# A change to a kernel

A Trainium2 kernel in Tile. Each change is traced through the code before it is run; then its result is given, and at the end why.

## The inputs

From the reference program:

~~~python
D_MODEL = 1024
BATCH = 1
SEQ = 512
DEPTH = 1
GRID_W = 64
CTX_LEN = 256
N_MOD = 6
EPS = 1e-6
RW_HEAD_DIM = 64
RW_HEADS = (D_MODEL // 2) // RW_HEAD_DIM
RW_WIDTH = RW_HEADS * RW_HEAD_DIM
RW_DECAY_LORA = 64
RW_AAA_LORA = 64
RW_GATE_LORA = 128
RW_GN_EPS = 1e-5 * RW_HEAD_DIM
CONV_K = 3
HG_KEY_DIM = 64
HG_VAL_DIM = 64
HG_HEADS = (D_MODEL // 2) // HG_VAL_DIM
HG_KWIDTH = HG_HEADS * HG_KEY_DIM
HG_VWIDTH = HG_HEADS * HG_VAL_DIM
HG_CHUNK = 32
D_MIX = RW_WIDTH + HG_VWIDTH
IN_SPLITS = (RW_WIDTH, RW_WIDTH, RW_WIDTH, 2 * RW_DECAY_LORA, 2 * RW_AAA_LORA, RW_GATE_LORA,
             HG_KWIDTH, HG_KWIDTH, HG_KWIDTH, HG_VWIDTH, HG_VWIDTH)
P_IN = sum(IN_SPLITS)
N_EXPERTS = 64
N_GROUPS = 8
TOPK_GROUPS = 4
TOP_K = 8
D_EXPERT = D_MODEL // 4
D_SHARED = D_MODEL // 4
ROUTE_SCALE = 2.5
MOE_BLOCK = 256
kernel_name = 'hybrid_rwkv7_hgrn2_moe_dit_layer'
~~~

The reference program's inputs, by name, type and shape:

~~~text
x: float32 [1, 512, 1024]
c: float32 [1, 1024]
ctx: float32 [1, 256, 1024]
c_ctx: float32 [1024]
w_mod: float32 [1, 1024, 6144]
b_mod: float32 [1, 6144]
norm1_g: float32 [1, 1024]
norm2_g: float32 [1, 1024]
w_in: float32 [1, 1024, 4480]
rw_conv: float32 [1, 3, 3, 1536]
rw_w0: float32 [1, 2, 512]
rw_w2: float32 [1, 2, 64, 512]
rw_a0: float32 [1, 2, 512]
rw_a2: float32 [1, 2, 64, 512]
rw_g2: float32 [1, 128, 512]
rw_k_k: float32 [1, 512]
rw_k_a: float32 [1, 512]
rw_r_k: float32 [1, 8, 64]
rw_lnx_g: float32 [1, 512]
rw_lnx_b: float32 [1, 512]
hg_lb_logits: float32 [2, 2, 512]
hg_norm_g: float32 [1, 64]
w_out: float32 [1, 1024, 1024]
router_w: float32 [1, 1024, 64]
router_b: float32 [1, 64]
exp_w_gate: float32 [1, 64, 1024, 256]
exp_w_up: float32 [1, 64, 1024, 256]
exp_w_down: float32 [1, 64, 256, 1024]
sh_w_gate: float32 [1, 1024, 256]
sh_w_up: float32 [1, 1024, 256]
sh_w_down: float32 [1, 256, 1024]
final_norm_g: float32 [1024]
~~~

## The kernel

This version passes the check below. Parts that the changes do not touch are left out, as marked.

~~~python
import math
from contextlib import ExitStack
import concourse.bass as bass
import concourse.tile as tile
from concourse import mybir
from concourse._compat import with_exitstack
F32 = mybir.dt.float32
FR = mybir.dt.float32r
BF = mybir.dt.bfloat16
I32 = mybir.dt.int32
U8 = mybir.dt.uint8
AF = mybir.ActivationFunctionType
OP = mybir.AluOpType
PSUM = bass.MemoryType.PSUM
D = 1024
SEQ = 512
CTX = 256
NT = SEQ + CTX
# ... lines 19 to 27 stand in the diff
@with_exitstack
def hybrid_layer(ctx, tc, x, c, xctx, c_ctx, w_mod, b_mod, norm1_g, norm2_g, w_in, rw_conv, rw_w0, rw_w2,
                 rw_a0, rw_a2, rw_g2, rw_k_k, rw_k_a, rw_r_k, rw_lnx_g, rw_lnx_b, hg_lb_logits, hg_norm_g,
                 w_out, router_w, router_b, exp_w_gate, exp_w_up, exp_w_down, sh_w_gate, sh_w_up, sh_w_down,
                 final_norm_g, out, dbg=None):
    nc = tc.nc
    act, dve, pool, pe = nc.scalar, nc.vector, nc.gpsimd, nc.tensor
    dbg = dbg or {}
    def bc(ap, shape):
        return ap.to_broadcast(shape)
    def dram2(t, off, dims):
        return bass.AP(tensor=t.tensor, offset=t.offset + off, ap=[list(d) for d in dims])
    const = ctx.enter_context(tc.tile_pool(name="const", bufs=1))
    fa = ExitStack()
    psc = [fa.enter_context(tc.tile_pool(name="psA", bufs=1, space=PSUM))]
    def psb(tag, name):
        return psc[0].tile([128, 512], F32, name=name, tag=tag, bufs=2)
# ... lines 45 to 48 left out
    jp = const.tile([128, 128], I32)
    pool.iota(jp, pattern=[[1, 128]], base=0, channel_multiplier=-1)
    ident = const.tile([128, 128], F32)
    dve.tensor_scalar(ident, jp, 0.0, None, op0=OP.is_equal)
    pidx_i = const.tile([128, 1], I32)
    pool.iota(pidx_i, pattern=[[1, 1]], base=0, channel_multiplier=1)
    pidx = const.tile([128, 1], F32)
    dve.tensor_copy(pidx, pidx_i)
    hm = const.tile([128, 2], F32)
    dve.tensor_scalar(hm[:, 0:1], pidx, 64.0, None, op0=OP.is_lt)
    dve.tensor_scalar(hm[:, 1:2], pidx, 64.0, None, op0=OP.is_ge)
# ... lines 60 to 65 left out
    dve.scalar_tensor_tensor(p64, hm[:, 1:2], -64.0, pidx, op0=OP.mult, op1=OP.add)
    col_i = const.tile([128, 64], I32)
# ... lines 68 to 76 left out
    for d in range(2):
        m = mk1
        if d == 0:
            dve.tensor_scalar(m[:, 0:64], colf, p64, None, op0=OP.is_gt)
            dve.tensor_scalar(m[:, 64:128], colf, p64, None, op0=OP.is_ge)
        else:
            for q0, pp in ((0, rp64), (64, p64)):
                s = slice(q0, q0 + 64)
                dve.tensor_scalar(m[s, 0:64], colf[s], pp[s], None, op0=OP.is_gt)
# ... lines 86 to 94 left out
    for d in range(2):
# ... lines 96 to 104 left out
        hgm.append(m)
    vr = const.tile([128, 128], F32, tag="rows")
# ... lines 107 to 124 left out
    pe.transpose(p[:, 0:128], vr, ident)
    dve.tensor_copy(vc, p[:, 0:128])
    cvr = const.tile([128, 128], F32, tag="rows")
# ... lines 128 to 133 left out
    pe.transpose(p[:, 0:128], cvr, ident)
    act.activation(cv, p[:, 0:128], AF.Copy)
# ... lines 136 to 142 left out
    for l in range(2):
        dve.tensor_tensor(lv[:, :, :, 1 + l], l3[:, :, l, :], lv[:, :, :, 0], OP.subtract)
# ... lines 145 to 161 left out
    dve.tensor_scalar(p32[:, 0:1], pidx, 32.0, None, op0=OP.is_ge)
    for q in (64.0, 96.0):
        dve.tensor_scalar(p32[:, 1:2], pidx, q, None, op0=OP.is_ge)
        dve.tensor_tensor(p32[:, 0:1], p32[:, 0:1], p32[:, 1:2], OP.add)
    dve.scalar_tensor_tensor(p32[:, 1:2], p32[:, 0:1], -32.0, pidx, op0=OP.mult, op1=OP.add)
# ... lines 167 to 171 left out
    dram = ctx.enter_context(tc.tile_pool(name="dram", bufs=1, space=bass.MemoryType.DRAM))
    def dt(name, shape):
        return dram.tile(list(shape), F32, name=name)
    WCT = {False: 64, True: 128}
    PKW = {lat: 256 + 6 * w + 128 for lat, w in WCT.items()}
    KT_d = {j: dt(f"kt{j}", (128, NT)) for j in range(4)}
    RT_d = {j: dt(f"rt{j}", (128, SEQ)) for j in range(4)}
    VT_d = {j: dt(f"vt{j}", (128, NT)) for j in range(4)}
    PK_d = {(j, lat): dt(f"pk{j}_{int(lat)}", (NCH - NCC if lat else NCC, 128, PKW[lat]))
            for j in range(4) for lat in (False, True)}
    VR_d = {j: dt(f"vr{j}", (NT, 128)) for j in range(4)}
    BN_d = {j: dt(f"bn{j}", (128, SEQ)) for j in range(4)}
    GT_d = {j: dt(f"gt{j}", (128, SEQ)) for j in range(4)}
    MR_d = dt("modrow", (1, 4 * D))
    H2_d = dt("h2", (SEQ, D))
    X1_d = dt("x1", (SEQ, D))
    ACC = dt("acc", (SEQ + 128, D))
    TB = dram.tile([64 * CAP, 4], F32, name="tb")
    fy = ExitStack()
    pers = fy.enter_context(tc.tile_pool(name="pers", bufs=1, side="right"))
    y_rw = pers.tile([128, 4, SEQ], F32)
    y_hg = pers.tile([128, 4, SEQ], F32)
    fw = ExitStack()
    rwc = fw.enter_context(tc.tile_pool(name="rwc", bufs=1, side="right"))
    PC = rwc.tile([128, 4, 2, NCH], F32)
    fh = ExitStack()
    hp = fh.enter_context(tc.tile_pool(name="hp", bufs=1))
    hTh = hp.tile([128, 8, NT], FR)
    hTl = hp.tile([128, 8, NT], FR)
    wp = fh.enter_context(tc.tile_pool(name="wp", bufs=2, reuse_waits="tile"))
    modc = const.tile([128, 16, 2], F32)
    with ExitStack() as es:
        mp = es.enter_context(tc.tile_pool(name="mp", bufs=2))
        xp = es.enter_context(tc.tile_pool(name="xp", bufs=6))
        hT = mp.tile([128, 8, NT], F32, name="hT", bufs=1)
        xts = []
        for t in range(6):
            src = xctx if t < 2 else x
            r0 = t if t < 2 else t - 2
            xt = xp.tile([128, D], F32, name="xt")
            nc.sync.dma_start(xt, dram2(src, r0 * 128 * D, [[D, 128], [1, D]]))
            xts.append(xt)
        ssx = const.tile([128, 6, 2], F32)
        for t in range(6):
            sq = xp.tile([128, D], F32, name="sq", bufs=2)
            act.activation(sq, xts[t], AF.Square, accum_out=ssx[:, t, 0:1])
# ... lines 218 to 221 left out
            for h in range(2):
                pt = prw("p_xt")
                for q in range(4):
                    kt = h * 4 + q
                    pe.transpose(pt[:, q * 128:q * 128 + 128], xts[t][:, kt * 128:kt * 128 + 128], ident)
                act.activation(hT[:, h * 4:h * 4 + 4, t * 128:t * 128 + 128],
                               pt.rearrange("p (q n) -> p q n", q=4), AF.Copy)
        pc = prw("p_modc")
        for m in range(4):
            pm = pmm("p_mod")
            for h in range(2):
                wm = mp.tile([128, 4, 512], F32, name="wm", bufs=3)
                nc.sync.dma_start(wm, dram2(w_mod, m * 512 + h * 512 * 6144, [[6144, 128], [128 * 6144, 4], [1, 512]]))
                for kt in (0, 2, 1, 3):
                    g = 2 * h + kt // 2
                    pe.matmul(pm[32 * g:32 * g + 32, :], sil[:, 4 * h + kt, :], wm[:, kt, :], start=(kt % 2 == 0),
                              stop=(kt % 2 == 1))
            mr = mp.tile([128, 512], F32, name="mr")
            act.activation(mr, pm, AF.Copy)
# ... lines 241 to 247 left out
                                 op0=OP.add, op1=OP.mult)
        for kt in range(8):
            for r, s in ((0, slice(CTX, NT)), (1, slice(0, CTX))):
                sc1, sh1 = modc[:, 8 + kt, r:r + 1], modc[:, kt, r:r + 1]
                act.activation(hTh[:, kt, s], hT[:, kt, s], AF.Identity, scale=sc1, bias=sh1)
                dve.tensor_scalar(hT[:, kt, s], hT[:, kt, s], sc1, sh1, op0=OP.mult, op1=OP.add)
            dve.tensor_tensor(hTl[:, kt], hT[:, kt], hTh[:, kt].bitcast(F32), OP.subtract)
    with tc.tile_pool(name="dfl", bufs=1, side="right", reuse_waits="tile") as dp:
        NR = 64 * CAP // 128
        ri = dp.tile([128, NR], I32)
        pool.iota(ri, pattern=[[1, NR]], base=0, channel_multiplier=NR)
        dve.tensor_scalar(ri, ri, 127, None, op0=OP.bitwise_and)
        dfl = dp.tile([128, NR, 4], F32)
        pool.memset(dfl, 0.0)
        dve.tensor_scalar(dfl[:, :, 2], ri, float(SEQ), None, op0=OP.add)
# ... lines 263 to 270 stand in the diff
    def wsplit():
        m = mseq[len(wsp)]
        w = wp.tile([128, 8, 128], F32, name="w_raw", bufs=3)
        nc.sync.dma_start(w, dram2(w_in, m * 128, [[4480, 128], [128 * 4480, 8], [1, 128]]))
        wh = wp.tile([128, 8, 128], FR, name="w_hi")
        wl = wp.tile([128, 8, 128], FR, name="w_lo")
        act.activation(wh, w, AF.Copy)
        dve.tensor_tensor(wl, w, wh.bitcast(F32), OP.subtract)
        wsp.append((m, wh, wl))
    pn_ = [0]
    def proj(m, with_ctx):
        i = pn_[0]
        pn_[0] += 1
        while len(wsp) < min(i + 2, len(mseq)):
            wsplit()
        assert wsp[i][0] == m
        _, wh, wl = wsp[i]
        out_ = []
        for nm, s in (("p_lat", slice(CTX, NT)), ("p_ctx", slice(0, CTX)))[:1 + with_ctx]:
            p = pmm(nm)
            for kt in range(8):
                o = p[:, 0:s.stop - s.start]
                pe.matmul(o, wh[:, kt, :], hTh[:, kt, s], start=(kt == 0), stop=False)
                pe.matmul(o, wl[:, kt, :], hTh[:, kt, s], start=False, stop=False)
                pe.matmul(o, wh[:, kt, :], hTl[:, kt, s], start=False, stop=(kt == 7))
            out_.append(o)
        return out_ if with_ctx else (out_[0], None)
    def evac(dst, pl, pc_, func=AF.Copy):
        act.activation(dst[:, CTX:], pl, func)
        if pc_ is not None:
            act.activation(dst[:, 0:CTX], pc_, func)
# ... lines 302 to 313 left out
    def tok_major(src, dst, alloc):
        for g0, g1 in ((0, 4), (4, 6)):
            pt = alloc("p_tok")
            for g in range(g0, g1):
                pe.transpose(pt[:, (g - g0) * 128:(g - g0) * 128 + 128], src[:, g * 128:g * 128 + 128], ident)
            act.activation(dst[:, g0:g1].rearrange("p g v -> p (g v)"), pt[:, 0:(g1 - g0) * 128], AF.Copy)
    def hgrn_pair(j):
        NG6 = NT // 128
        hq = hqs[j % 2]
        qg = hq.tile([128, 2, SEQ], F32, name="qg")
        for i, m, sc_ in ((0, 15 + j, 0.125), (1, 31 + j, 1.0)):
            pl, _ = proj(m, False)
            act.activation(qg[:, i], pl, AF.Sigmoid)
            dve.scalar_tensor_tensor(qg[:, i], pl, sc_, qg[:, i], op0=OP.mult, op1=OP.mult)
        qs, gs = qg[:, 0], qg[:, 1]
        Vt = hq.tile([128, NG6, 128], F32, name="Vt")
        pl, pcx = proj(27 + j, True)
        iT = hq.tile([128, NT], F32, name="iT")
        evac(iT, pl, pcx)
# ... lines 333 to 335 left out
        for d in range(2):
            ck = hq.tile([128, 2, NT], F32, name="ck")
            pl, pcx = proj(19 + 4 * d + j, True)
# ... lines 339 to 341 left out
            for s_, pp_ in ((slice(CTX, NT), pl), (slice(0, CTX), pcx)):
                act.activation(sp[:, s_], pp_, AF.Sigmoid)
                act.activation(ck[:, 1, s_], pp_, AF.Sigmoid, scale=-1.0)
            act.activation(sp, sp, AF.Ln, scale=olb, bias=lbc)
# ... lines 346 to 355 left out
            dve.tensor_tensor(e1, cl, bc(cum[:, 8:24, mid:mid + 1], [128, 16, 32]), OP.subtract)
            k0 = hq.tile([128, 16, 32], F32, name="k0")
            act.activation(k0, e1, AF.Exp, scale=-1.0)
# ... lines 359 to 367 left out
            dve.tensor_tensor(ke, bc(cum[:, :, end:end + 1], [128, 24, 32]), cum, OP.subtract)
# ... lines 369 to 372 left out
            pre = hq.tile([128, NG6, 4], F32, name="pre")
            suf = hq.tile([128, NG6, 4], F32, name="suf")
            Dg = hq.tile([128, NG6], F32, name="Dg")
            pool.memset(pre[:, :, o4[0]:o4[0] + 1], 1.0)
            pool.memset(suf[:, :, o4[3]:o4[3] + 1], 1.0)
            for a in range(3):
                u, v_ = o4[a], o4[a + 1]
                dve.tensor_tensor(pre[:, :, v_], pre[:, :, u], D4[:, :, u], OP.mult)
# ... lines 381 to 384 left out
            dve.tensor_tensor(q3, qe, bc(pre[:, 2:].rearrange("p g n -> p (g n)")[:, :, None], [128, 16, 32]), OP.mult)
# ... lines 386 to 401 left out
            kr_ = slice(32 * ksec, 32 * ksec + 64)
            e1_ = e1.rearrange("p a b -> p (a b)")
            for g in (0, 2):
                for h in range(2):
                    r = slice(64 * h, 64 * h + 64)
# ... lines 407 to 409 left out
                    p2 = pa[:, 384:512].rearrange("p (g i) -> p g i", g=2)
                    for i in range(2):
                        gs_ = slice((g + i) * 128, (g + i) * 128 + 128)
# ... lines 413 to 415 left out
                        pe.matmul(p2[kr_, i], k2[r, g + i].rearrange("p n b -> p (n b)"),
# ... lines 417 to 419 left out
                    for n in range(2):
                        r0 = 64 * n + 32 * (1 - odd)
                        c0 = 64 * n + 32 * odd
                        act.activation(Pv[r0:r0 + 32, :, c0:c0 + 32], p1[r0:r0 + 32, :, n, :], AF.Copy)
                    c0 = 32 * qsec
                    act.activation(Pv[kr_, :, c0:c0 + 64], p2[kr_], AF.Copy)
# ... lines 426 to 428 left out
            order = [0, 1, 2, 3, 4, 5] if d == 0 else [1, 0, 5, 4, 3, 2]
            st = hq.tile([128, NG6, 128], F32, name="hst")
            pool.memset(st, 0.0)
            for i, g in enumerate(order[:5]):
                pkv = psb('c', "p_kv")
                pe.matmul(pkv[:, 0:128], k3t[:, g, :], Vt[:, g, :], start=True, stop=True)
                nx = order[i + 1]
                for h in range(2):
                    r = slice(64 * h, 64 * h + 64)
# ... lines 438 to 443 left out
            po = psb('c', "p_o")
            for g in range(4):
                s = slice(g * 128, g * 128 + 128)
                pe.matmul(po[:, s], st[:, 2 + g, :], q3[:, s], start=True, stop=False)
                for h in range(2):
                    r = slice(64 * h, 64 * h + 64)
                    pe.matmul(po[r, s], Vt[:, 2 + g, r], Pg[:, g, h, :], start=False, stop=True)
            if d == 0:
                act.activation(y, po, AF.Copy)
            else:
                dve.tensor_tensor(y, y, po, OP.add)
        osq = hq.tile([128, SEQ], F32, name="osq", tag="e1")
        act.activation(osq, y, AF.Square)
# ... lines 457 to 469 left out
    hqs = [fq.enter_context(tc.tile_pool(name="hqa", bufs=1, side="right", reuse_waits="tile"))]
    fv = ExitStack()
    cvp = fv.enter_context(tc.tile_pool(name="cvp", bufs=2, side="right", reuse_waits="tile"))
# ... lines 473 to 490 left out
    def conv(m, dst, with_ctx):
        pl, pcx = proj(m, with_ctx)
        rw_, rc_ = raws[rawn[0] % 2]
        rawn[0] += 1
        k_ = lambda tap: cv[:, tap * 12 + m:tap * 12 + m + 1]
# ... lines 496 to 502 left out
        act.activation(dl, p3, AF.Copy, scale=k_(4))
# ... lines 504 to 519 left out
    def rw_cols(j):
        for m, t, ctx_ in ((4 + j, KT_d, True), (j, RT_d, False), (8 + j, VT_d, True)):
            dst = cvp.tile([128, NT if ctx_ else SEQ], F32, name="cdst")
# ... lines 523 to 527 left out
    st_ = [{} for _ in range(4)]
    def rw_head(j):
# ... lines 530 to 533 left out
        sq = pp.tile([128, NT], F32, name="sqk", tag="b_")
        act.activation(sq, kT, AF.Square, scale=V('kk', j))
# ... lines 536 to 558 left out
        st_[j].update(kT=kT, rT=rT, kk=kk, kds=[])
# ... lines 560 to 592 left out
        act.activation(a_, a_, AF.Identity, scale=V('ka', j), bias=omka[:, j:j + 1])
        yield
        act.activation(cs, cs, AF.Exp, scale=KAPPA)
# ... lines 596 to 602 left out
        for c0, c1 in parts:
# ... lines 604 to 610 left out
        for c0, c1 in parts:
# ... lines 612 to 619 left out
        st_[j][d] = bk, ar
        yield
    def pk(j, lat, f0, f1, rows=slice(0, 128)):
# ... lines 623 to 625 left out
        return bass.AP(tensor=t.tensor, offset=t.offset + rows.start * W + f0,
                       ap=[[W, rows.stop - rows.start], [128 * W, n], [1, f1 - f0]])
    def blk(t, d, q):
        return bass.AP(tensor=t.tensor, offset=t.offset + (d * 2 + q) * NCH * 2 * 1024,
                       ap=[[32, 32], [1024, 2 * NCH], [1, 32]])
    def rw_scores(j, d):
        bk, ar = st_[j][d]
        SA = st_[j]["SA"]
# ... lines 634 to 660 left out
        for n in range(0, NCH, 4):
            pt = psb("s", "p_kb")
# ... lines 663 to 683 left out
    def rw_systems(j):
        SA = st_[j]["SA"]
# ... lines 686 to 710 left out
    def rw_merge(j):
# ... lines 712 to 717 left out
        NH = NCH // 2
# ... lines 719 to 721 left out
        for n0 in (0, NH):
            n1 = n0 + NH
            p1 = psb("s", "p_m1")
            p2 = psb("s", "p_m2")
            nk = NH * 64
# ... lines 727 to 747 left out
    pl, pcx = proj(12, True)
    evac(twd, pl, pcx, AF.Tanh)
    pl, pcx = proj(13, True)
    evac(adt, pl, pcx)
    pl, _ = proj(14, False)
    act.activation(sgd, pl, AF.Sigmoid)
    for j in range(4):
        pg = prw("p_gate")
# ... lines 756 to 759 left out
    def rw_chain(j):
# ... lines 761 to 764 left out
        for n0, n1 in ((0, NCC), (NCC, NCH)):
            for d in range(2):
                c0 = step_chunk(n0, d)
                ap = bass.AP(tensor=v.tensor, offset=v.offset + c0 * 8192, ap=[[128, 64], [8192 - 16384 * d, n1 - n0], [1, 128]])
                ldq.dma_start(Wv[64 - 64 * d:128 - 64 * d, n0:n1, d, :], ap)
        for n in range(NCH):
            cns = [step_chunk(n, d) for d in range(2)]
            lat = n >= NCC
            last = n == NCH - 1
# ... lines 774 to 784 left out
            for d in range(2):
                r = slice(64 * d, 64 * d + 64)
                rv = slice(64 - 64 * d, 128 - 64 * d)
# ... lines 788 to 795 left out
            act.activation(Rs, pR[:, 0:128], AF.Copy)
            pU = psb(tg, "p_u")
            for d in range(2):
                r = slice(64 * d, 64 * d + 64)
# ... lines 800 to 802 left out
                if d == 0:
                    act.activation(W[r, d, :], pU[r, 0:128], AF.Copy)
# ... lines 805 to 807 left out
            if not last:
# ... lines 809 to 814 left out
                for h in range(2):
                    o = slice(64 * h, 64 * h + 64)
# ... lines 817 to 821 left out
            if lat:
# ... lines 823 to 829 left out
                for d in range(2):
                    t0 = (cns[d] - NCC) * 64
                    yv = y_rw[:, j, t0:t0 + 64]
                    if n < NCC + 4:
                        act.activation(yv, pY[:, d * 64:d * 64 + 64], AF.Copy)
# ... lines 835 to 837 left out
            if not last:
                S = Sn
        bon = cp.tile([128, SEQ], F32, name="bon", bufs=1)
# ... lines 841 to 844 left out
        dve.tensor_tensor(y, y, pm, OP.subtract)
        sq = cp.tile([128, SEQ], F32, name="gsq", tag="gte", bufs=1)
        act.activation(sq, y, AF.Square)
        pq = psb(tg, "p_var")
        pe.matmul(pq, bones64, sq, start=True, stop=True)
        dve.tensor_scalar(sq, pq, GN_EPS, None, op0=OP.add)
        act.activation(sq, sq, AF.Sqrt)
        dve.reciprocal(sq, sq)
        dve.tensor_tensor(y, y, sq, OP.mult)
        dve.tensor_scalar(y, y, V('lg', j), V('lb', j), op0=OP.mult, op1=OP.add)
        gt = cp.tile([128, SEQ], F32, name="gte", tag="gte", bufs=1)
# ... lines 856 to 858 left out
    def mod_rows():
        for m in range(4, 12):
            pm = psb("h", "p_mod2")
            for half in range(2):
# ... lines 863 to 865 left out
                for kt in (0, 2, 1, 3):
                    g = 2 * half + kt // 2
                    pe.matmul(pm[32 * g:32 * g + 32, :], sil[:, 4 * half + kt, :], wm[:, kt, :],
                              start=(kt % 2 == 0), stop=(kt % 2 == 1))
            mr = mo.tile([128, 512], F32, name="mr2")
            act.activation(mr, pm, AF.Copy)
# ... lines 872 to 876 left out
            nc.sync.dma_start(MR_d[:, (m - 4) * 512:(m - 3) * 512], br)
            yield
    def out_hg():
        wo = mo.tile([128, 4, D], F32, name="wo1")
        nc.sync.dma_start(wo, dram2(w_out, 512 * D, [[D, 128], [128 * D, 4], [1, D]]))
        g1r = mo.tile([128, D], F32, name="g1r")
        nc.sync.dma_start(g1r, dram2(MR_d, 0, [[0, 128], [1, D]]))
        for t in range(4):
            ts = slice(t * 128, t * 128 + 128)
            xt = mo.tile([128, D], F32, name="xt1", bufs=2)
            nc.sync.dma_start(xt, dram2(x, t * 128 * D, [[D, 128], [1, D]]))
            tp = mo.tile([128, D], F32, name="tp1", bufs=2)
            for n in range(2):
                yield
                po = prw("p_out1")
                for kt in range(4):
                    pe.matmul(po, y_hg[:, kt, ts], wo[:, kt, n * 512:n * 512 + 512], start=(kt == 0), stop=(kt == 3))
                cs_ = slice(n * 512, n * 512 + 512)
                dve.tensor_tensor(tp[:, cs_], po, g1r[:, cs_], OP.mult)
            pool.tensor_tensor(tp, tp, xt, OP.add)
            nc.sync.dma_start(X1_d[ts, :], tp)
    def drain(*gs):
        for g in gs:
            for _ in g:
                pass
    def weave(*gs):
        live = [[iter(g), n] for g, n in gs]
        while live:
            for it in list(live):
                for _ in range(it[1]):
                    if next(it[0], live) is live:
# ... lines 908 to 918 left out
    hqs.append(fq.enter_context(tc.tile_pool(name="hqb", bufs=1, side="right", reuse_waits="tile")))
# ... lines 920 to 923 left out
    pp = fr.enter_context(tc.tile_pool(name="pp", bufs=1, reuse_waits="tile"))
    xa = fr.enter_context(tc.tile_pool(name="xa", bufs=1, reuse_waits="tile"))
    fq.close()
    fz = ExitStack()
    cp = fz.enter_context(tc.tile_pool(name="cp", bufs=2, side="right", reuse_waits="tile"))
    xq = fz.enter_context(tc.tile_pool(name="xq", bufs=1, side="right", reuse_waits="tile"))
# ... lines 930 to 934 left out
    def sa():
        for j in range(4):
            yield from rw_head(j)
            while j >= 2 and not merged[j - 2]:
                yield
            st_[j]["SA"] = xq.tile([128, NCH, 2, 64], F32, name="SA", bufs=2)
            yield from chained(rw_oper(j, 0), rw_scores(j, 0), rw_oper(j, 1), rw_scores(j, 1))
            st_[j]["sc"] = True
    def sb():
        for j in range(4):
            while "sc" not in st_[j]:
# ... lines 946 to 949 left out
    def run():
        nonlocal mo
        m, b, fill, act_, nx = sa(), sb(), None, [], 0
        while True:
            if m and next(m, m) is m:
                m = None
            if b and next(b, b) is b:
                b = None
                fr.close()
                mo = fz.enter_context(tc.tile_pool(name="mo", bufs=1, reuse_waits="tile"))
                fill = chained(mod_rows(), out_hg())
            if fill and next(fill, fill) is fill:
                fill = None
            if len(act_) < 2 and nx < 4 and merged[nx]:
                act_.append(rw_chain(nx))
                nx += 1
            for c in list(act_):
                for _ in range(1 if m else 2):
                    if next(c, c) is c:
                        act_.remove(c)
                        break
            if not (m or b or fill or act_) and nx == 4:
                return
    mo = None
    run()
    fz.close()
    fw.close()
    fa.close()
    if dbg.get('yrw') is not None:
        nc.sync.dma_start(dbg['yrw'], y_rw)
# ... lines 980 to 991 stand in the diff
    ls = fs.enter_context(tc.tile_pool(name="ls", bufs=1, side="right", reuse_waits="tile"))
# ... lines 993 to 998 stand in the diff
    nc.sync.dma_start(wo, dram2(w_out, 0, [[D, 128], [128 * D, 4], [1, D]]))
# ... lines 1000 to 1006 stand in the diff
    bcast_row(n2r, norm2_g, 0, D)
    dve.scalar_tensor_tensor(s2r, s2r, 1.0, n2r, op0=OP.add, op1=OP.mult)
    rw_t = lc.tile([128, 8, 64], F32)
    nc.sync.dma_start(rw_t, dram2(router_w, 0, [[512, 128], [64, 8], [1, 64]]))
    rb_t = lc.tile([128, 64], F32)
    bcast_row(rb_t, router_b, 0, 64)
    shgu = ls.tile([128, 2, 2048], F32)
    nc.sync.dma_start(shgu[:, 0], dram2(sh_w_gate, 0, [[2048, 128], [1, 2048]]))
# ... lines 1015 to 1022 stand in the diff
    tri_i = lc.tile([128, 8, 8], I32)
    pool.iota(tri_i, pattern=[[1, 8], [-1, 8]], base=0, channel_multiplier=0)
    dve.tensor_scalar(trig, tri_i, 0.0, None, op0=OP.is_gt)
    tris = lc.tile([128, 128], BF)
    dve.tensor_scalar(tris, jp, 0.0, None, op0=OP.is_gt)
# ... lines 1028 to 1034 stand in the diff
    scat = []
    def pst(tag, n, name):
        return psc[0].tile([128, 512], F32, name=name, tag=tag, bufs=n)
    def ffn_in(halves, pl):
        pg = pst("gu", 2, "p_gu")
        for kt in range(8):
            for r, lhs, w in halves:
                pe.matmul(pg[r], lhs(kt), w[0][:, :, kt * 256:kt * 256 + 256], start=(kt == 0), stop=(kt == 7))
        return pg
    def ffn_out(pg, halves, pl):
        sl = pl.tile([128, 256], F32, name="sl", bufs=2)
        act.activation(sl, pg[:, 0:256], AF.Silu)
        av = pl.tile([128, 2, 128], F32, name="av", bufs=2)
        dve.tensor_tensor(av.rearrange("s t p -> s p t"), sl.rearrange("s (p t) -> s p t", t=2),
                          pg[:, 256:512].rearrange("s (p t) -> s p t", t=2), OP.mult)
        pt = pst("at", 1, "p_at")
        for t in range(2):
            pe.transpose(pt[:, t * 128:t * 128 + 128], av[:, t, :], ident)
        at = pl.tile([128, 256], F32, name="at", bufs=2)
        act.activation(at, pt[:, 0:256], AF.Copy)
        py = [pst("py", 3, "p_y0"), pst("py", 3, "p_y1")]
        for n in range(2):
            for t in range(2):
                for r, lhs, w in halves:
                    pe.matmul(py[n][r], at[:, t * 128 + r.start:t * 128 + r.stop],
                              w[1][:, t * 1024 + n * 512:t * 1024 + n * 512 + 512], start=(t == 0), stop=(t == 1))
        return py
    for t in range(4):
# ... lines 1063 to 1082 stand in the diff
        nc.sync.dma_start(H2_d[ts, :], h2.rearrange("s k p -> s (k p)"))
        for h in range(2):
            pt = pst("pt", 2, "p_h2")
            for q in range(4):
                pe.transpose(pt[:, q * 128:q * 128 + 128], h2[:, h * 4 + q, :], ident)
            act.activation(h2T[:, h * 4:h * 4 + 4, ts], pt.rearrange("p (q n) -> p q n", q=4), AF.Copy)
        pr = pst("at", 1, "p_rt")
        for kt in range(8):
            pe.matmul(pr[:, 0:64], h2T[:, kt, ts], rw_t[:, kt, :], start=(kt == 0), stop=(kt == 7))
        sc = lw.tile([128, 64], F32, name="sc")
        act.activation(sc, pr[:, 0:64], AF.Sigmoid)
        sv = lw.tile([128, 64], F32, name="sv")
        dve.tensor_tensor(sv, sc, rb_t, OP.add)
        m8 = lw.tile([128, 8, 8], F32, name="m8")
        for g in range(8):
            dve.max(m8[:, g, :], sv[:, g * 8:g * 8 + 8])
        gs = lw.tile([128, 8], F32, name="gs")
        dve.tensor_tensor(gs, m8[:, :, 0], m8[:, :, 1], OP.add)
        c1 = lw.tile([128, 8, 8], F32, name="c1")
        c2 = lw.tile([128, 8, 8], F32, name="c2")
        ga, gb = bc(gs[:, None, :], [128, 8, 8]), bc(gs[:, :, None], [128, 8, 8])
        dve.tensor_tensor(c1, ga, gb, OP.is_gt)
# ... lines 1105 to 1107 left out
        gm = lw.tile([128, 2, 8], F32, name="gm")
        dve.tensor_reduce(gm[:, 1], c1, mybir.AxisListType.X, OP.add)
        dve.tensor_scalar(gm[:, 0], gm[:, 1], 3.5, None, op0=OP.is_lt)
        dve.tensor_scalar(gm[:, 1], gm[:, 0], 1e30, -1e30, op0=OP.mult, op1=OP.add)
        sm = lw.tile([128, 64], F32, name="sm")
# ... lines 1113 to 1115 left out
        t8 = lw.tile([128, 8], F32, name="t8")
        dve.max(t8, sm)
        ix = lw.tile([128, 8], mybir.dt.uint32, name="ix")
        dve.max_index(ix, t8, sm)
        ef = lw.tile([128, 8], F32, name="ef")
        dve.tensor_copy(ef, ix)
        mr_ = lw.tile([128, 64], F32, name="mrep")
        dve.match_replace(mr_, t8, sm, -2e30)
        dve.tensor_tensor(Ms[:, t, :], mr_, sm, OP.not_equal)
        pp_ = pst("at", 1, "p_pos")
# ... lines 1126 to 1128 left out
        pos = lw.tile([128, 64], F32, name="pos")
        dve.tensor_copy(pos, pp_[:, 0:64])
        gj = lw.tile([128, 8], F32, name="gj")
        pj_ = lw.tile([128, 8], F32, name="pj_")
        scr = lw.tile([128, 64], F32, name="scr")
        for k in range(8):
            dve.scalar_tensor_tensor(scr, iota64, ef[:, k:k + 1], pos, op0=OP.is_equal, op1=OP.mult,
                                     accum_out=pj_[:, k:k + 1])
        dve.scalar_tensor_tensor(pj_, ef, float(CAP), pj_, op0=OP.mult, op1=OP.add)
        ti = lw.tile([128, 8], I32, name="ti", bufs=4)
        dve.tensor_copy(ti, pj_)
        for k in range(8):
            dve.scalar_tensor_tensor(scr, iota64, ef[:, k:k + 1], sc, op0=OP.is_equal, op1=OP.mult,
                                     accum_out=gj[:, k:k + 1])
        gsum = lw.tile([128, 1], F32, name="gsum")
        dve.tensor_reduce(gsum, gj, mybir.AxisListType.X, OP.add)
        te = lw.tile([128, 8, 4], F32, name="te", bufs=4)
        dve.tensor_copy(te, bc(tokf[:, t:t + 1][:, :, None], [128, 8, 4]))
        dve.reciprocal(gsum, gsum)
        dve.tensor_scalar(te[:, :, 1], gj, gsum, 2.5, op0=OP.mult, op1=OP.mult)
        for k in range(8):
            st = pool.indirect_dma_start(out=TB, out_offset=bass.IndirectOffsetOnAxis(ap=ti[:, k:k + 1], axis=0),
                                         in_=te[:, k, :], in_offset=None)
            for o in scat:
                tc.declare_no_dep(st.ins, o.ins, reason="rows of the list are distinct")
            scat.append(st)
    LT2 = ls.tile([64, 256, 4], F32)
    nc.sync.dma_start(LT2.rearrange("e s f -> e (s f)"), TB.rearrange("(e s) f -> e (s f)", s=CAP)[:, 0:1024])
    pcn = pst("py", 3, "p_cnt")
    for u in range(4):
        pe.matmul(pcn[:, 0:64], ones, Ms[:, u, :], start=(u == 0), stop=(u == 3))
    for u in range(4):
        pe.matmul(pcn[0:64, 64:65], Ms[:, u, :], ones[:, 0:1], start=(u == 0), stop=(u == 3))
# ... lines 1162 to 1170 stand in the diff
    dve.tensor_reduce(rankc, G, mybir.AxisListType.X, OP.add)
    GT = ls.tile([64, 64], BF)
    dve.tensor_scalar(GT, keyr[0:64], keyc, None, op0=OP.is_lt)
    P = ls.tile([64, 64], F32)
    dve.tensor_scalar(P, iota64[0:64], rankc, None, op0=OP.is_equal)
    prk = pst("py", 3, "p_rank")
    pe.matmul(prk[0:1, 0:64], pidx[0:64], P, start=True, stop=True)
    dve.tensor_copy(esr, prk[0:1, 0:64])
    pcap = pst("py", 3, "p_cap")
# ... lines 1180 to 1189 stand in the diff
    dve.tensor_tensor(cntr, cntr, cap, OP.subtract)
    for q in range(4):
        dve.tensor_scalar(fl[:, q], cntr, 128.0 * q + 0.5, None, op0=OP.is_gt)
        dve.tensor_copy(vl[:, 0, q], iota64)
        dve.scalar_tensor_tensor(vl[:, 1, q], iota64, float(CAP), cap, op0=OP.mult, op1=OP.add)
        if q:
            dve.tensor_scalar(vl[:, 1, q], vl[:, 1, q], 128.0 * q, None, op0=OP.add)
    flf = fl.rearrange("p q e -> p (q e)")
    onesf = ls.tile([128, 256], F32)
    dve.memset(onesf, 1.0)
    dve.tensor_tensor_scan(cu, onesf, flf, 0.0, OP.mult, OP.add)
    dve.tensor_tensor(cu, cu, flf, OP.subtract)
    L2 = ls.tile([128, 3], F32)
    s256 = ls.tile([128, 256], F32)
    for i in range(2):
        vf = vl[:, i].rearrange("p q e -> p (q e)")
        dve.tensor_tensor(vf, vf, flf, OP.mult)
        dve.scalar_tensor_tensor(s256, cu, pidx, vf, op0=OP.is_equal, op1=OP.mult, accum_out=L2[:, i:i + 1])
    dve.tensor_reduce(L2[:, 2:3], flf, mybir.AxisListType.X, OP.add)
    px_ = pst("py", 3, "p_l2")
    pe.transpose(px_[0:3, 0:128], L2, ident)
    L2t = ls.tile([3, 128], I32)
    dve.tensor_copy(L2t, px_[0:3, 0:128])
# ... lines 1213 to 1311 stand in the diff
        o = nc.sync.value_load(xrow[0:1, bass.ds(i + 64, 1)], min_val=0, max_val=63 * CAP + SEQ)
        lx = mw.tile([128, 4], F32, name="lx", bufs=1)
# ... lines 1314 to 1320 stand in the diff
    with tc.For_i(0, nx) as i:
# ... lines 1322 to 1336 stand in the diff
        dve.tensor_scalar(ss[:, 0:1], ss[:, 0:1], 1.0 / D, EPS, op0=OP.mult, op1=OP.add)
        act.activation(ss[:, 1:2], ss[:, 0:1], AF.Sqrt)
        dve.reciprocal(ss[:, 1:2], ss[:, 1:2])
        dve.scalar_tensor_tensor(at, at, ss[:, 1:2], fr, op0=OP.mult, op1=OP.mult)
        nc.sync.dma_start(of[ts, :], at)
    fd.close()
_INS = ['x', 'c', 'ctx', 'c_ctx', 'w_mod', 'b_mod', 'norm1_g', 'norm2_g', 'w_in', 'rw_conv', 'rw_w0', 'rw_w2',
        'rw_a0', 'rw_a2', 'rw_g2', 'rw_k_k', 'rw_k_a', 'rw_r_k', 'rw_lnx_g', 'rw_lnx_b', 'hg_lb_logits',
        'hg_norm_g', 'w_out', 'router_w', 'router_b', 'exp_w_gate', 'exp_w_up', 'exp_w_down', 'sh_w_gate',
        'sh_w_up', 'sh_w_down', 'final_norm_g']
def kernel(**inputs):
    import numpy as np
    import concourse.bacc as bacc
    from concourse.bass_utils import run_bass_kernel_spmd
    nc = bacc.Bacc("TRN2", target_bir_lowering=False, num_devices=1)
    arrays, args = {}, []
    for name in _INS:
        a = np.ascontiguousarray(inputs[name])
        arrays[f"in_{name}_dram"] = a
        args.append(nc.dram_tensor(f"in_{name}_dram", a.shape, mybir.dt.from_np(a.dtype), kind="ExternalInput").ap())
    args.append(nc.dram_tensor("out_0_dram", (1, SEQ, D), F32, kind="ExternalOutput").ap())
# ... lines 1358 to 1361 left out
~~~

## The check

Each version is built for the chip and then run in the instruction-level simulator with its race detector on. The run must end, and the outputs must be finite and agree with the reference within bounds. A version can fail by a data race, a semaphore race, a deadlock, NaN or inf, wrong values, a read of memory that it has not written, or a refusal by the build. The simulator fills memory that was never written with NaN and refuses most reads of bytes that still belong to an earlier tile. Tile gives a tile its slot at its first write; tiles of one tag take their slots in the order in which the code first writes them, while other ready work may be reordered; a deadlock over slots is found when the kernel is built. The race detector takes semaphore waits and drains, with what follows from them, as order. Queue order serves between TensorE's matmuls and transposes, except in the row-tile case below; on another engine it does not order a compute instruction's write after an earlier compute instruction's read, whatever the distance. It also counts as data races, when nothing orders them, two engines on one PSUM bank and 32-partition quadrant, reads included; two matmuls from different row tiles of one tiling mode into one bank and quadrant; and two Pool instructions in which different Q7 cores both read or both write the same 16 partitions, the cores being counted from each operand's start partition. A wait on an engine's compute instruction covers its earlier compute instructions. Most reads of SBUF or PSUM bytes last written under another tensor's name are refused, padding included.

## Change 1, to the kernel above

~~~diff
--- before.py
+++ after.py
@@ -19,9 +19,9 @@
 NCH = NT // 64
 NCC = CTX // 64
 CAP = 640
-LAG = 4
-NWL, NWR = 2, 3
-NBIG, NONE = 6, 32
+NW = 5
+NP = 2
+NONE, NTWO, NFOUR = 32, 22, 8
 KAPPA = math.exp(-0.5)
 EPS = 1e-6
 GN_EPS = 64e-5
@@ -263,8 +263,7 @@
         nc.sync.dma_start(TB.rearrange("(p r) f -> p (r f)", p=128), dfl.rearrange("p r f -> p (r f)"))
         zt = dp.tile([128, D], F32)
         pool.memset(zt, 0.0)
-        for q in range(5):
-            nc.sync.dma_start(ACC[q * 128:(q + 1) * 128, :], zt)
+        nc.sync.dma_start(ACC[SEQ:SEQ + 128, :], zt)
     mseq = [12, 13, 14] + [m for j in range(4) for m in (4 + j, j, 8 + j)]
     mseq += [m for j in range(4) for m in (15 + j, 31 + j, 27 + j, 19 + j, 23 + j)]
     wsp = []
@@ -980,12 +979,18 @@
         nc.sync.dma_start(dbg['yhg'], y_hg)
     psc[0] = ctx.enter_context(tc.tile_pool(name="psC", bufs=1, space=PSUM, reuse_waits="tile"))
     late = ctx.enter_context(tc.tile_pool(name="late", bufs=1, reuse_waits="tile"))
-    x1 = late.tile([128, 4, D], F32)
-    NTWO = (64 - NONE) // 2
-    NBLK = NONE + NBIG + NTWO
+    B2, BP = NONE, NONE + 3
+    BF_ = BP + NTWO // 2
+    BS = BF_ + NFOUR // 4
+    NBLK = BS + NP
+    NSUB = 2 + NTWO // 2
     LI = late.tile([128, NBLK, 2], I32)
-    LI2 = late.tile([64, NTWO], I32)
+    LI2 = late.tile([64, NSUB + 3 * (NFOUR // 4)], I32)
     LG = late.tile([128, NBLK], F32)
+    identr = late.tile([128, 128], FR)
+    dve.tensor_copy(identr, ident)
+    g2r = late.tile([128, D], F32)
+    wl = late
     esr = late.tile([1, 64], I32)
     xrow = late.tile([1, 192], I32)
     fs = ExitStack()
@@ -993,6 +998,14 @@
     fc = ExitStack()
     lc = fc.enter_context(tc.tile_pool(name="lc", bufs=1, reuse_waits="tile"))
     lw = fc.enter_context(tc.tile_pool(name="lw", bufs=2, reuse_waits="tile"))
+    def load(er, pl):
+        nb = NP if pl is wl else NW - NP
+        wgu = pl.tile([128, 2, 2048], F32, name="wgu", bufs=nb)
+        wd = pl.tile([128, 2048], F32, name="wd", bufs=nb)
+        for dst, src in ((wgu[:, 0], exp_w_gate), (wgu[:, 1], exp_w_up), (wd, exp_w_down)):
+            v = src.rearrange("o e a b -> (o e) (a b)")
+            i = nc.sync.dma_start(dst, v[bass.ds(er, 1), :].rearrange("o (p f) -> (o p) f", p=128))
+        return wgu, wd, i.ins
     def bcast_row(dst, t, off, n):
         nc.sync.dma_start(dst, dram2(t, off, [[0, 128], [1, n]]))
     wo = lc.tile([128, 4, D], F32)
@@ -1000,7 +1013,7 @@
     g1r = lc.tile([128, D], F32)
     s2r = lc.tile([128, D], F32)
     sh2r = lc.tile([128, D], F32)
-    n2r = lc.tile([128, D], F32)
+    n2r = lw.tile([128, D], F32, name="n2r", tag="sq2", bufs=2)
     bcast_row(g1r, MR_d, 0, D)
     bcast_row(sh2r, MR_d, D, D)
     bcast_row(s2r, MR_d, 2 * D, D)
@@ -1015,8 +1028,8 @@
     nc.sync.dma_start(shgu[:, 1], dram2(sh_w_up, 0, [[2048, 128], [1, 2048]]))
     shd = ls.tile([128, 2048], F32)
     nc.sync.dma_start(shd, dram2(sh_w_down, 0, [[2048, 128], [1, 2048]]))
-    g2r = ls.tile([128, D], F32)
     bcast_row(g2r, MR_d, 3 * D, D)
+    sload = [load(i, wl) for i in range(NP)]
     h2T = ls.tile([128, 8, SEQ], F32)
     iota64 = colf
     trig = lc.tile([128, 8, 8], F32)
@@ -1028,7 +1041,9 @@
     ones = ls.tile([128, 128], BF)
     dve.memset(ones, 1.0)
     Ms = ls.tile([128, 4, 64], BF)
-    tokid = lc.tile([128, 4], I32)
+    tokid = late.tile([128, 4], I32)
+    ones32 = late.tile([128, 1], F32)
+    dve.memset(ones32, 1.0)
     pool.iota(tokid, pattern=[[128, 4]], base=0, channel_multiplier=1)
     tokf = lc.tile([128, 4], F32)
     dve.tensor_copy(tokf, tokid)
@@ -1063,20 +1078,22 @@
         ts = slice(t * 128, t * 128 + 128)
         xt = lw.tile([128, D], F32, name="xt2")
         nc.sync.dma_start(xt, X1_d[ts, :])
+        x1 = lw.tile([128, D], F32, name="sq2", bufs=2)
         for n in range(2):
             po = pst("gu", 2, "p_out")
             for kt in range(4):
                 pe.matmul(po, y_rw[:, kt, ts], wo[:, kt, n * 512:n * 512 + 512], start=(kt == 0), stop=(kt == 3))
             cs_ = slice(n * 512, n * 512 + 512)
-            dve.tensor_tensor(x1[:, t, cs_], po, g1r[:, cs_], OP.mult)
-            dve.tensor_tensor(x1[:, t, cs_], x1[:, t, cs_], xt[:, cs_], OP.add)
+            dve.tensor_tensor(x1[:, cs_], po, g1r[:, cs_], OP.mult)
+            dve.tensor_tensor(xt[:, cs_], x1[:, cs_], xt[:, cs_], OP.add)
         sq = lw.tile([128, D], F32, name="sq2", bufs=2)
+        nc.sync.dma_start(ACC[ts, :], xt)
         ss = lw.tile([128, 2], F32, name="ss2")
-        act.activation(sq, x1[:, t], AF.Square, accum_out=ss[:, 0:1])
+        act.activation(sq, xt, AF.Square, accum_out=ss[:, 0:1])
         dve.tensor_scalar(ss[:, 0:1], ss[:, 0:1], 1.0 / D, EPS, op0=OP.mult, op1=OP.add)
         act.activation(ss[:, 1:2], ss[:, 0:1], AF.Sqrt)
         dve.reciprocal(ss[:, 1:2], ss[:, 1:2])
-        dve.scalar_tensor_tensor(sq, x1[:, t], ss[:, 1:2], s2r, op0=OP.mult, op1=OP.mult)
+        dve.scalar_tensor_tensor(sq, xt, ss[:, 1:2], s2r, op0=OP.mult, op1=OP.mult)
         h2 = lw.tile([128, 8, 128], F32, name="h2")
         dve.tensor_tensor(h2.rearrange("s k p -> s p k"), sq.rearrange("s (p k) -> s p k", k=8),
                           sh2r.rearrange("s (p k) -> s p k", k=8), OP.add)
@@ -1162,9 +1179,17 @@
     cntr = ls.tile([128, 64], F32)
     dve.tensor_copy(cntr, pcn[:, 0:64])
     keyr = ls.tile([128, 64], F32)
-    dve.scalar_tensor_tensor(keyr, cntr, 64.0, iota64, op0=OP.mult, op1=OP.subtract)
+    pre = ls.tile([128, 4, 64], F32)
+    pcol = ls.tile([64, 2], F32)
+    for m, k_, v in ((pre[:, 0], pre[:, 1], iota64), (pcol[:, 0:1], pcol[:, 1:2], pidx[0:64])):
+        dve.tensor_scalar(m, v, NP - 0.5, None, op0=OP.is_gt)
+        dve.tensor_scalar(k_, m, -1e6, 1e6, op0=OP.mult, op1=OP.add)
+        dve.tensor_tensor(k_, k_, v, OP.add)
+    dve.tensor_tensor(keyr, cntr, pre[:, 0], OP.mult)
+    dve.scalar_tensor_tensor(keyr, keyr, 64.0, pre[:, 1], op0=OP.mult, op1=OP.subtract)
     keyc = ls.tile([64, 1], F32)
-    dve.scalar_tensor_tensor(keyc, pcn[0:64, 64:65], 64.0, pidx[0:64], op0=OP.mult, op1=OP.subtract)
+    dve.tensor_tensor(keyc, pcn[0:64, 64:65], pcol[:, 0:1], OP.mult)
+    dve.scalar_tensor_tensor(keyc, keyc, 64.0, pcol[:, 1:2], op0=OP.mult, op1=OP.subtract)
     G = ls.tile([64, 64], BF)
     rankc = ls.tile([64, 1], F32)
     dve.tensor_scalar(G, keyr[0:64], keyc, None, op0=OP.is_gt)
@@ -1180,10 +1205,11 @@
     pe.matmul(pcap[:, 0:64], ones[0:64], GT, start=True, stop=True)
     cap = ls.tile([128, 64], F32)
     cap2 = ls.tile([128, 64], F32)
-    dve.tensor_scalar(cap, pcap[:, 0:64], NBIG - 0.5, 128.0, op0=OP.is_lt, op1=OP.mult)
-    dve.tensor_scalar(cap2, pcap[:, 0:64], NONE - 0.5, 64.0, op0=OP.is_lt, op1=OP.mult)
-    dve.tensor_tensor(cap, cap, cap2, OP.add)
-    dve.tensor_scalar(cap, cap, 64.0, None, op0=OP.add)
+    dve.tensor_scalar(cap, pcap[:, 0:64], 63.5 - NP, 96.0, op0=OP.is_gt, op1=OP.mult)
+    for r, c_ in ((1, 64.0), (5, 64.0), (NONE, 64.0), (NONE + NTWO, 32.0)):
+        dve.tensor_scalar(cap2, pcap[:, 0:64], r - 0.5, c_, op0=OP.is_lt, op1=OP.mult)
+        dve.tensor_tensor(cap, cap, cap2, OP.add)
+    dve.tensor_scalar(cap, cap, 32.0, None, op0=OP.add)
     fl = ls.tile([128, 4, 64], F32)
     vl = ls.tile([128, 2, 4, 64], F32)
     cu = ls.tile([128, 256], F32)
@@ -1213,99 +1239,106 @@
     for i in range(3):
         nc.sync.dma_start(xrow[0:1, i * 64:i * 64 + 64], L2t[i:i + 1, 0:64])
     pl_ = pst("at", 1, "p_slots")
-    plv = pl_[:, 0:192].rearrange("p (f b) -> p f b", f=3)
+    plv = pl_[:, 0:3 * NBLK].rearrange("p (f b) -> p f b", f=3)
+    sub = pl_[:, 3 * NBLK:3 * NBLK + NSUB + 3 * (NFOUR // 4)]
+    def slots(f, b, nb, s0, n, r0, step=1, i=0):
+        ex = P[:, r0:r0 + step * (nb - 1) + 1:step]
+        pe.matmul(plv[n * i:n * i + n, f, b:b + nb], LT2[:, s0:s0 + n, f], ex, start=True, stop=True)
+        if i and f == 2:
+            c0 = b - B2 - 1 if n == 64 else NSUB + (i - 1) * (NFOUR // 4)
+            pe.matmul(sub[0:n, c0:c0 + nb], LT2[:, s0:s0 + n, f], ex, start=True, stop=True)
     for f in range(3):
-        pe.matmul(plv[:, f, 0:NONE], LT2[:, 0:128, f], P[:, 0:NONE], start=True, stop=True)
-        pe.matmul(plv[:, f, NONE:NONE + NBIG], LT2[:, 128:256, f], P[:, 0:NBIG], start=True, stop=True)
-        for h in range(2):
-            pe.matmul(plv[64 * h:64 * h + 64, f, NONE + NBIG:NBLK], LT2[:, 0:64, f], P[:, NONE + h::2],
-                      start=True, stop=True)
-    pe.matmul(pl_[0:64, 192:192 + NTWO], LT2[:, 0:64, 2], P[:, NONE + 1::2], start=True, stop=True)
+        slots(f, 0, NONE, 0, 128, 0)
+        slots(f, B2, 1, 128, 128, 0)
+        for i in range(2):
+            slots(f, B2 + 1, 2, 128, 64, 1 + i, 2, i)
+            slots(f, BP, NTWO // 2, 0, 64, NONE + i, 2, i)
+        for i in range(4):
+            slots(f, BF_, NFOUR // 4, 0, 32, NONE + NTWO + i, 4, i)
+        slots(f, BS, NP, 0, 128, 64 - NP)
     dve.tensor_copy(LI[:, :, 0], plv[:, 0, 0:NBLK])
     dve.tensor_copy(LI[:, :, 1], plv[:, 2, 0:NBLK])
-    dve.tensor_copy(LI2, pl_[0:64, 192:192 + NTWO])
+    dve.tensor_copy(LI2[:, 0:NSUB], sub[0:64, 0:NSUB])
+    dve.tensor_copy(LI2[0:32, NSUB:], sub[0:32, NSUB:])
     act.activation(LG, plv[:, 1, 0:NBLK], AF.Copy)
     fc.close()
+    def add_rows(py, g, rows, pl, yo_bufs):
+        yo = pl.tile([128, D], F32, name="yo", bufs=yo_bufs)
+        for n in range(2):
+            cs_ = slice(n * 512, n * 512 + 512)
+            dve.scalar_tensor_tensor(yo[:, cs_], py[n], g, g2r[:, cs_], op0=OP.mult, op1=OP.mult)
+        for r, ix in rows:
+            pool.indirect_dma_start(out=ACC, out_offset=bass.IndirectOffsetOnAxis(ap=ix, axis=0),
+                                    in_=yo[r], in_offset=None, compute_op=OP.add)
     full = slice(0, 128)
     for t in range(4):
         hv = [(full, (lambda kt, t=t: h2T[:, kt, t * 128:t * 128 + 128]), (shgu, shd))]
         pg = ffn_in(hv, ls)
-        py = ffn_out(pg, hv, ls)
-        st_ = ls.tile([128, D], F32, name="sht", bufs=1)
-        for n in range(2):
-            cs_ = slice(n * 512, n * 512 + 512)
-            dve.tensor_tensor(st_[:, cs_], py[n], g2r[:, cs_], OP.mult)
-        pool.tensor_tensor(x1[:, t], x1[:, t], st_, OP.add)
+        add_rows(ffn_out(pg, hv, ls), ones32, [(full, tokid[:, t:t + 1])], ls, 1)
     fs.close()
     fy.close()
     fd = ExitStack()
     mw = fd.enter_context(tc.tile_pool(name="mw", bufs=2, reuse_waits="tile"))
-    wl = fd.enter_context(tc.tile_pool(name="wl", bufs=NWL, reuse_waits="tile"))
-    wr = fd.enter_context(tc.tile_pool(name="wr", bufs=NWR, side="right", reuse_waits="tile"))
-    nload = [0]
+    wr = fd.enter_context(tc.tile_pool(name="wr", bufs=NW - NP, side="right", reuse_waits="tile"))
+    nload = [NP]
     last = []
     def expert(r):
         with tc.issue_after(last[-1]) if last else ExitStack():
             return nc.sync.value_load(esr[0:1, r:r + 1], min_val=0, max_val=63)
-    def load(er):
-        pl = wl if nload[0] % (NWL + NWR) < NWL else wr
+    def weights(r):
+        if r >= 64 - NP:
+            return sload[r - 64 + NP][0:2]
+        pl = wl if nload[0] % NW < NP else wr
         nload[0] += 1
-        wgu = pl.tile([128, 2, 2048], F32, name="wgu")
-        wd = pl.tile([128, 2048], F32, name="wd")
-        for dst, src in ((wgu[:, 0], exp_w_gate), (wgu[:, 1], exp_w_up), (wd, exp_w_down)):
-            v = src.rearrange("o e a b -> (o e) (a b)")
-            i = nc.sync.dma_start(dst, v[bass.ds(er, 1), :].rearrange("o (p f) -> (o p) f", p=128))
-        last.append(i.ins)
-        return wgu, wd
+        *w, i = load(expert(r), pl)
+        last.append(i)
+        return w
     def front(tok):
-        xg = mw.tile([128, D], F32, name="xg", bufs=4)
-        pool.indirect_dma_start(out=xg, out_offset=None, in_=H2_d,
+        xg = mw.tile([128, D], FR, name="xg", bufs=4)
+        pool.indirect_dma_start(out=xg.bitcast(F32), out_offset=None, in_=H2_d,
                                 in_offset=bass.IndirectOffsetOnAxis(ap=tok, axis=0))
         xT = mw.tile([128, 8, 128], F32, name="xT")
         for h in range(2):
-            pt = pst("pt", 2, "p_xg")
+            pt = psc[0].tile([128, 512], FR, name="p_xg", tag="pt", bufs=2)
             for q in range(4):
                 kt = h * 4 + q
-                pe.transpose(pt[:, q * 128:q * 128 + 128], xg[:, kt * 128:kt * 128 + 128], ident)
-            act.activation(xT[:, h * 4:h * 4 + 4].rearrange("p k n -> p (k n)"), pt, AF.Copy)
+                pe.transpose(pt[:, q * 128:q * 128 + 128], xg[:, kt * 128:kt * 128 + 128], identr)
+            act.activation(xT[:, h * 4:h * 4 + 4].rearrange("p k n -> p (k n)"), pt.bitcast(F32), AF.Copy)
         return xT
     def back(pg, halves, g, rows):
-        py = ffn_out(pg, halves, mw)
-        yo = mw.tile([128, D], F32, name="yo", bufs=3)
-        act.activation(yo[:, 0:512], py[0], AF.Copy, scale=g)
-        dve.tensor_scalar(yo[:, 512:1024], py[1], g, None, op0=OP.mult)
-        for (r, _, _), ix in zip(halves, rows):
-            pool.indirect_dma_start(out=ACC, out_offset=bass.IndirectOffsetOnAxis(ap=ix, axis=0),
-                                    in_=yo[r], in_offset=None, compute_op=OP.add)
+        add_rows(ffn_out(pg, halves, mw), g, [(h[0], ix) for h, ix in zip(halves, rows)], mw, 3)
     def halves_of(xT, ws):
         n = 128 // len(ws)
         return [(slice(n * i, n * i + n), (lambda kt, i=i: xT[:, kt, n * i:n * i + n]), w) for i, w in enumerate(ws)]
-    order = []
-    kinds = {0: [('big', r) for r in range(NBIG)], 1: [('one', r) for r in range(NBIG, NONE)],
-             2: [('two', r) for r in range(NONE, 64, 2)]}
-    nk = [len(kinds[k]) for k in range(3)]
-    for i in range(sum(nk)):
-        k = max((k for k in range(3) if kinds[k]), key=lambda k: len(kinds[k]) / nk[k])
-        order.append(kinds[k].pop(0))
-    blocks = []
-    for kind, r in order:
-        if kind == 'two':
-            blocks.append(([r, r + 1], NONE + NBIG + (r - NONE) // 2))
-        else:
-            blocks.append(([r], r))
-            if kind == 'big':
-                blocks.append((None, NONE + r))
+    kinds = [[[([r], BS + r - 64 + NP)] for r in range(64 - NP, 64)],
+             [[([0], 0), ([0], B2)]] + [[([r], r), ([r + 1], r + 1), ([r, r + 1], B2 + 1 + r // 2)] for r in (1, 3)],
+             [[([r], r)] for r in range(5, NONE)],
+             [[([NONE + 2 * i, NONE + 2 * i + 1], BP + i)] for i in range(NTWO // 2)],
+             [[([NONE + NTWO + 4 * i + q for q in range(4)], BF_ + i)] for i in range(NFOUR // 4)]]
+    order = kinds[0]
+    kinds = [list(k) for k in kinds[1:]]
+    nk = [len(k) for k in kinds]
+    while any(kinds):
+        order.append(max((k for k in zip(kinds, nk) if k[0]), key=lambda k: len(k[0]) / k[1])[0].pop(0))
     pend = None
-    for rs_, b in blocks:
-        if rs_:
-            ws = [load(expert(r)) for r in rs_]
-        hv = halves_of(front(LI[:, b, 0:1]), ws)
-        pg = ffn_in(hv, mw)
-        if pend:
-            back(*pend)
-        p2 = b - NONE - NBIG
-        rows = [LI[:, b, 1:2]] if p2 < 0 else [LI[0:64, b, 1:2], LI2[:, p2:p2 + 1]]
-        pend = (pg, hv, LG[:, b:b + 1], rows)
+    for group in order:
+        held = {}
+        for rs_, b in group:
+            for r in rs_:
+                if r not in held:
+                    held[r] = weights(r)
+            hv = halves_of(front(LI[:, b, 0:1]), [held[r] for r in rs_])
+            pg = ffn_in(hv, mw)
+            if pend:
+                back(*pend)
+            n = 128 // len(rs_)
+            rows = [LI[0:n, b, 1:2]]
+            if len(rs_) == 2:
+                rows.append(LI2[0:n, b - B2 - 1:b - B2])
+            for i in range(len(rs_) - 1 if n == 32 else 0):
+                c0 = NSUB + i * (NFOUR // 4) + b - BF_
+                rows.append(LI2[0:n, c0:c0 + 1])
+            pend = (pg, hv, LG[:, b:b + 1], rows)
     back(*pend)
     def extra(i):
         er = nc.sync.value_load(xrow[0:1, bass.ds(i, 1)], min_val=0, max_val=63)
@@ -1314,7 +1347,7 @@
         nc.sync.dma_start(lx, bass.AP(tensor=TB.tensor, offset=TB.offset + o * 4, ap=[[4, 128], [1, 4]]))
         li = mw.tile([128, 4], I32, name="li", bufs=1)
         dve.tensor_copy(li, lx)
-        ws = [load(er)]
+        ws = [load(er, wr)[0:2]]
         hv = halves_of(front(li[:, 0:1]), ws)
         back(ffn_in(hv, mw), hv, lx[:, 1:2], [li[:, 2:3]])
     nx = nc.values_load(xrow[0:1, 128:129], min_val=0, max_val=64)
@@ -1322,15 +1355,11 @@
         extra(i)
     fr = mw.tile([128, D], F32, name="fr", tag="yo", bufs=3)
     bcast_row(fr, final_norm_g, 0, D)
-    g2f = mw.tile([128, D], F32, name="g2f", tag="yo", bufs=3)
-    bcast_row(g2f, MR_d, 3 * D, D)
     of = out.rearrange("b s d -> (b s) d")
     for t in range(4):
         ts = slice(t * 128, t * 128 + 128)
         at = mw.tile([128, D], F32, name="acct", tag="xg", bufs=4)
         nc.sync.dma_start(at, ACC[ts, :])
-        dve.tensor_tensor(at, at, g2f, OP.mult)
-        dve.tensor_tensor(at, at, x1[:, t], OP.add)
         sq = mw.tile([128, D], F32, name="sq3", tag="xT")
         ss = mw.tile([128, 2], F32, name="ss3")
         act.activation(sq, at, AF.Square, accum_out=ss[:, 0:1])
~~~

### Trace

**Step 1. Hunks in order.**
- Constants: NW=5, NP=2, NONE=32, NTWO=22, NFOUR=8.
- Prologue: only `ACC[SEQ:SEQ+128]` is zeroed.
- Late pool: `x1` goes; `identr`, `g2r` and `wl = late` come; `LI2` becomes [64,19].
- `load` moves up, with tags `wgu`/`wd` and bufs 2 or 3.
- `n2r` joins tag `sq2`; `sload` is filled early; `tokid` and `ones32` are in `late`.
- Token loop: `x1` takes tag `sq2`, and the sum is put in `xt` and stored to `ACC`.
- Ranking keys, capacities and slot matmuls change.
- `add_rows` multiplies by `g2r`; the shared expert adds into `ACC`.
- `front` transposes in float32r; groups of one, two and four experts appear; the tail loses `g2f` and `x1`.

**Step 2. Block numbers.** B2=32, BP=35, BF_=35+11=46, BS=48, NBLK=50, NSUB=13. `plv` takes columns 0..149 and `sub` takes 150..168, inside one 512-column bank. `LI2` has 13+6=19 columns, which equals the `sub` width.

**Step 3. Are ranks and capacities consistent?** For experts 0 and 1, `m` is 0 and `k_` is 1e6+v, so the keys are -1000000 and -1000001: ranks 62 and 63. The others have key 64*count-v, at least -63. fp32 holds all of these exactly. `cap` by rank:
- rank 0: 64+64+64+32+32=256
- ranks 1..4: 192
- ranks 5..31: 128
- ranks 32..53: 64
- ranks 54..61: 32
- ranks 62, 63: 96+32=128

Blocks: rank 0 has blocks 0 and B2 (slots 0..255). Ranks 1..4 have 128 plus a 64 half. Pairs have 64, quads 32, BS 128. All agree. `sload[r - 64 + NP]` gives expert 0 for rank 62, matching `esr` order.

**Step 4. Slot matmuls.** Quads: `P[:, 54+i : 59+i : 4]` gives ranks 54+i and 58+i, for i=3 ranks 57 and 61. Output partitions are 32i..32i+31, starts 0/32/64/96, legal column tiles. Pairs: 32+i step 2, last 52+i, 11 columns. B2+1: ranks 1,3 and 2,4. Every `plv` column of 0..49 is written on all 128 partitions: 33..45 by two halves, 46 and 47 by four quarters. Does one `start=True` spoil another's data? It clears bits, not bytes, and each group is a single matmul, so nothing accumulates later. All contract over LT2 partitions 0..63, hence one row tile.

`sub`: for n=64, c0=b-33 gives 0..1 and 2..12; for n=32, c0=13+2(i-1) gives 13..18. The copies read `sub[0:64, 0:13]` and `sub[0:32, 13:19]`, exactly the written areas. The reader uses `b - B2 - 1` for pairs and `NSUB + i*2 + b - BF_` for quads; both match.

**Step 5. Duplicate destinations inside one accumulate DMA?** The Trainium skill's DMA page says repeated indices lose addends. A default row's destination is 512+(row & 127), and 640 is 5*128, so any 128 consecutive slots have distinct defaults. Each half or quarter has its own DMA. Extra blocks begin at e*640+cap+128q; with cap 64 and q=3 that is 448, ending at 576, below 640. Real tokens are distinct per expert. `tokid` column t is t*128+p, distinct as well.

**Step 6. Is ACC fully written before it is read?** Rows 512..639 come from `zt`, rows 0..511 from `nc.sync.dma_start(ACC[ts, :], xt)`. `xt` holds X1_d plus g1*out, is not written after that store, and only reads follow. The adds name ACC as a tracked DRAM tile, so each waits for the stores and the previous add. The final value is x1 + g2*(shared + routed); dropping `g2f` matches `g2r` inside `add_rows`. Values agree.

**Step 7. Tag `sq2`, two slots.** First writes: n2r, x1(0), sq(0), x1(1), sq(1). Each later one needs one of the two slots free; n2r's only reader is the `s2r` operation before the loop, and x1(0) is last read by the add into `xt`. No cycle.

**Step 8. Weight slots: can the sync queue lock?** `sload` is loads 0,1 in `wl`. From nload=2 come wr,wr,wr,wl,wl, so load n reuses n-5. Order after the BS blocks: rank 0 (load 2), rank 5 (3), pair 32/33 (4,5), quad 54..57 (6..9). Load 9 reuses load 4, whose `wd` is read by the pair's `ffn_out`, issued after the quad's `ffn_in`. The quad's `ffn_in` needs only `wgu` of load 9, and that DMA precedes the `wd` DMA in `load`. The waiting `wd` therefore blocks nothing that `ffn_in` needs. Two adjacent quads would keep the queue waiting longer: load n+1 would wait for n-4, with more `wgu` behind it. The ratio rule takes the second quad only when the other kinds have fallen to about one half, so they are never adjacent. After a quad, a pair at most reuses n-4 with its last `wd`, the same harmless shape. Triple-block groups hold two loads and load one at a time.

**Step 9. Space.** In the token phase, bytes per partition: late 55584 (49152 of it weights), lc about 31776, lw about 30464, ls about 65408, pers 16384; together 199616. Usable space is about 208 KiB, leaving about 13,200 for `const`. Its printed tiles are mostly 512 bytes or less; several are in omitted lines, so the total cannot be formed exactly. This remains a risk.

**Step 10. float32r transposes.** `xg` is FR but filled through `bitcast(F32)`, so no DMA cast arises. `identr` is written by a converting copy. The PSUM tile is FR, equal to the input dtype as a transpose requires, and is read through bitcast. Whether the builder demands a rounding producer for `xg`, the Trainium skill does not say. Any rounding of the value hits only expert inputs, since routing uses the fp32 `h2T`. Error would be small.

**Step 11. Remaining operands.** `add_rows`: in0 PSUM, scalar `g` in SBUF, in1 `g2r` in SBUF, one PSUM tensor only. `keyc` takes one PSUM and one SBUF input. Quad `ffn_in` interleaves four accumulation groups over kt, in four different quadrants, which the Trainium skill's PSUM page calls independent. Inside the loop, `load(er, wr)[0:2]` unpacks properly and `g2r` lives in `late`.

**Step 12. Weighing.** No certain fault was found. Residual risks are the space total and a builder rule on float32r producers. The riskiest new access is the quad weight reuse, traced in step 8. The forecast is a pass.

Verdict before the run: it passes the check (chance of passing: 73 in 100).

### Result

The version passed the check.

## Why change 1 passed

A near version deadlocked:

~~~text
DeadlockException: Deadlock detected!
Tile wgu_10352 (needed by I-10354, InstDMACopy from kernel.py::1006) is waiting for a slot of tag 'wgu' (without tag= or offset=, a tile's tag is its name) of pool 'late' (bufs=1); all of that tag's slots are held by wgu_10338.
Tile xT_10570 (needed by I-10576, InstActivation from kernel.py::1305) is waiting for a slot of tag 'xT' (without tag= or offset=, a tile's tag is its name) of pool 'mw' (bufs=2); all of that tag's slots are held by xT_10389, xT_10474.
Tile p_xg_10640 (needed by I-10641, InstMatmult from kernel.py::1304) is waiting for a slot of tag 'pt' of pool 'psC' (bufs=2); all of that tag's slots are held by p_xg_10571, p_xg_10577.
[cut]
~~~

From that version to this one:

~~~diff
--- before.py
+++ after.py
@@ -1000,6 +1000,7 @@
     lw = fc.enter_context(tc.tile_pool(name="lw", bufs=2, reuse_waits="tile"))
     def load(er, pl):
-        wgu = pl.tile([128, 2, 2048], F32, name="wgu")
-        wd = pl.tile([128, 2048], F32, name="wd")
+        nb = NP if pl is wl else NW - NP
+        wgu = pl.tile([128, 2, 2048], F32, name="wgu", bufs=nb)
+        wd = pl.tile([128, 2048], F32, name="wd", bufs=nb)
         for dst, src in ((wgu[:, 0], exp_w_gate), (wgu[:, 1], exp_w_up), (wd, exp_w_down)):
             v = src.rearrange("o e a b -> (o e) (a b)")
~~~

The easiest place to break is the number of weight slots on the left side. The change sets `wl = late`, and `late` is opened with `bufs=1`, while `if nload[0] % NW < NP` sends two loads of every five there. `bufs=nb`, with `nb = NP if pl is wl else NW - NP`, keeps two slots.

The near version lacks it, and its message says tag 'wgu' of pool 'late' (bufs=1) is held by wgu_10338 while wgu_10352 waits.

Walking the ratio rule from `nload = [NP]` gives the first quad loads 6 to 9 and the second quad loads 35 to 38. Loads 35 and 36 both go to `wl`. The ids fit this quad: two loads 14 apart, then room for two more before xT_10389. The message does not name the group, so this is likely.

All four loads are issued before that quad's `ffn_in`, whose matmuls need both tiles. The first tile cannot be released before those matmuls, and they cannot run without the second. With two slots both fit. The waits on `xT` and `pt` likely follow from the stalled block.

The rule, from the message and the code, is that tiles of one tag needed together need as many slots. Tile finds this at build, so nothing reaches a chip.

The trace in hindsight. The forecast was right. Step 8 decided it: load n reuses load n-5, and no load waits on a tile whose readers need that load. It took the slot counts from step 1's "bufs 2 or 3" and never set them against the `bufs=1` of `late`. It also walked only the first quad, which puts one load (6) in `wl`; the second quad, loads 35 to 38, puts two there, and that is where one slot fails. Step 9 rested on left-out lines and step 10 left a builder rule open. The pass settles that the space suffices and that the build accepts the float32r transposes; it settles nothing about the chip's rounding.

To carry over. When a tag is moved into a pool with another default `bufs`, walk the loads to the group that places most tiles in that tag at once, and check that the tag's slots cover all tiles one matmul group needs together.
